# A change to a kernel

A Trainium2 kernel in raw Bass. Each change is traced through the code before it is run; then its result is given, and at the end why.

## The inputs

From the reference program:

~~~python
D_MODEL = 1024
BATCH = 1
SEQ = 256
DEPTH = 1
HEAD_DIM = 64
FOX_HEADS = D_MODEL // 2 // HEAD_DIM
RWKV_HEADS = D_MODEL // 2 // HEAD_DIM
FOX_WIDTH = FOX_HEADS * HEAD_DIM
RWKV_WIDTH = RWKV_HEADS * HEAD_DIM
D_MIX = FOX_WIDTH + RWKV_WIDTH
Q_BLOCK = 128
RMS_EPS = 1e-6
LNX_EPS = 64e-5
DECAY_LORA = max(32, int(round(1.8 * D_MODEL ** 0.5 / 32)) * 32)
ICLR_LORA = max(32, int(round(1.8 * D_MODEL ** 0.5 / 32)) * 32)
GATE_LORA = max(32, int(round(0.6 * D_MODEL ** 0.8 / 32)) * 32)
FOX_SPLITS = [FOX_WIDTH, FOX_WIDTH, FOX_WIDTH, FOX_WIDTH, FOX_HEADS, FOX_HEADS, FOX_HEADS]
RWKV_SPLITS = [RWKV_WIDTH, RWKV_WIDTH, RWKV_WIDTH, DECAY_LORA, ICLR_LORA, GATE_LORA]
FOX_COLS = sum(FOX_SPLITS)
RWKV_COLS = sum(RWKV_SPLITS)
D_IN_PROJ = FOX_COLS + RWKV_COLS
FORGET_BIAS_MEAN = 3.0
N_EXPERTS = 64
N_GROUPS = 8
TOPK_GROUPS = 4
TOP_K = 6
D_EXPERT = 256
D_SHARED = 256
ROUTED_SCALE = 2.5
EXPERT_BLOCK = 256
GROUP_HEADS = 4
N_GROUPS_2 = 4
N_IN = sum(IN_SIZES)
def setup_inputs(seed=0):
    out = dict(first_inputs(seed))
    for name, value in second_inputs(seed + 1).items():
        if name != "x":
            out[name + "_2"] = value
    return out
def setup_inputs(seed=0):
    import zlib
    import numpy as np
    out = dict(_drawn_inputs(seed))
    spreads = {}
    factors = {'fox_qn_g': 3.002,
     'fox_kn_g': 3.23,
     'rw_decay_up': 12.095,
     'mlstm_norm_2': 3.22,
     'hgrn_norm_2': 3.206,
     'ffn_conv_b_2': 8.0,
     'fox_on_g': 3.223,
     'rw_lnx_g': 3.026,
     'rw_lnx_b': 5.112}
    for name, (base, spread) in spreads.items():
        noise = np.random.default_rng([zlib.crc32(name.encode()), seed]).standard_normal(out[name].shape)
        drawn = base * np.exp(spread * noise) if base else spread * noise
        out[name] = jnp.asarray(drawn.astype(out[name].dtype))
    for name, factor in factors.items():
        out[name] = (out[name] * factor).astype(out[name].dtype)
    return out
~~~

## The kernel

This version passes the check below. Parts that the changes do not touch are left out, as marked.

~~~python
import math
from contextlib import ExitStack
import concourse.bass as bass
import numpy as np
from concourse import mybir
F32 = mybir.dt.float32
I32 = mybir.dt.int32
F32R = mybir.dt.float32r
ALU = mybir.AluOpType
ACT = mybir.ActivationFunctionType
AX = mybir.AxisListType
P = 128
T = 2
D = 1024
KT = D // P
BANK = 512
HD = 64
HEADS = 8
W1 = HEADS * HD
FOX_COLS = 4 * W1 + 3 * HEADS
# ... lines 21 to 50 left out
LEVELS = 7
def shape_constants():
# ... lines 53 to 56 left out
    c["ident"] = f(row == col)
# ... lines 58 to 62 left out
    c["wkv_mask"] = f(np.concatenate([strict, incl, strict, incl], 1))
    lv = []
    for level in range(LEVELS):
# ... lines 66 to 78 left out
    for level in range(LEVELS):
# ... lines 80 to 86 left out
    c["upper"] = f(np.concatenate([(row // (1 << level)) % 2 == 1 for level in range(LEVELS)], 1))
# ... lines 88 to 106 left out
CONST_0 = ("ident", "triu")
CONST_1 = ("mid", "causal", "wkv_mask", "level", "halves", "pairs")
CONST_2 = ("anti", "causal_t", "tril_strict", "level_t", "span", "upper", "neg_head", "bucket")
def build(nc, A, consts, out):
# ... lines 111 to 123 left out
    with ctx:
# ... lines 125 to 137 left out
        cst = {}
        for name in CONST_0:
            cst[name] = sb("c_" + name, list(consts[name].shape))
# ... lines 141 to 145 left out
        LATE_UNITS = 2 * KT
# ... lines 147 to 153 left out
        for name in CONST_1:
            cst[name] = sb("c_" + name, list(consts[name].shape), rw_stack)
# ... lines 156 to 164 left out
        with ExitStack() as before_heads:
            kv_prev = sb("kv_prev", [P, T, 2 * W1], before_heads)
            q_aug = sb("q_aug", [P, T, HEADS, AUG], before_heads)
            k_aug = sb("k_aug", [P, T, HEADS, AUG], before_heads)
# ... lines 169 to 172 left out
        ws = sb("ws", [P, 8, T * HEADS], side_stack)
        RT_, AT_, BT_, KTT_ = range(4)
# ... lines 175 to 180 left out
        forget_b = sb("forget_b", [P, HEADS], wkv_stack)
# ... lines 182 to 189 left out
        with ExitStack() as in_heads:
            q_augT = sb("q_augT", [AUG, HEADS, T * P], in_heads)
            k_augT = sb("k_augT", [AUG, HEADS, T * P], in_heads)
# ... lines 193 to 195 left out
        tilT = sb("tilT", [P, 4, 4, P], wkv_stack)
        gram = sb("gram", [P, HEADS, 4, P], wkv_stack)
        amat = sb("amat", [P, HEADS, P], wkv_stack)
        inv = sb("inv", [P, HEADS, P], wkv_stack)
        invT = tmp[:, :].rearrange("p (h c) -> p h c", h=HEADS)
# ... lines 201 to 217 left out
        for name in CONST_2:
            cst[name] = sb("c_" + name, list(consts[name].shape), par_stack)
# ... lines 220 to 322 left out
        bank = [ctx.enter_context(nc.psum_tensor(f"bank{i}", [P, BANK], F32)) for i in range(8)]
# ... lines 324 to 328 left out
        sc_mm = sem("sc_mm")
        sc_evac = sem("sc_evac")
# ... lines 331 to 377 left out
        wkv_w = sem("wkv_w")
        wkv_mm = sem("wkv_mm")
        wkv_upd = sem("wkv_upd")
# ... lines 381 to 463 left out
        def job(kind, w, lo, n, kt=KT, bias=None):
            dst = lambda slot: ring[:, slot, 0:kt * n].rearrange("p (k n) -> p k n", k=kt)
            parts = [(dst, A[w].rearrange("(k p) n -> p k n", p=P)[:, :, lo:lo + n])]
            if bias is not None:
                parts.append((lambda slot: ring[0:1, slot, KT * BANK:KT * BANK + n],
# ... lines 469 to 474 left out
        for lo, n in IN_JOBS:
# ... lines 476 to 489 left out
        ROW_OF = (gate1, mod[:, SH, :], mod[:, SC, :], mod[:, GT, :])
        N_ROWS = 2 * len(ROW_OF)
        outputs = {}
        for j, (kind, *_rest) in enumerate(jobs):
# ... lines 494 to 501 left out
            if j == J_OUT - 1:
                for i in range(N_ROWS):
# ... lines 504 to 529 left out
        def of_half(a, u, lo=0, n=UNIT):
            lo += u % 2 * UNIT
            return a[:, (IN2_SLOT + u // 2) % RING, lo:lo + n]
        def of_unit(a, u, lo=0, n=UNIT):
            lo += u % 2 * UNIT
            return a[:, (J_FFN + u // 2) % RING, lo:lo + n]
        def lin_bank(o):
            return o % 2 + 2 * (o in [outputs[(J_OUT + 1, t)] for t in range(T)]
                                or o in [outputs[(("row", i), 0)] for i in range(N_ROWS)])
        def after(j, t=0):
# ... lines 540 to 546 left out
        TP_TIL = TP_PROB + HEADS
# ... lines 548 to 552 left out
        SC_GRAM = 18
        SC_ROUTER = SC_GRAM + 21
# ... lines 555 to 559 left out
        SC_X = SC_HG + 3 * (LEVELS + 1)
# ... lines 561 to 567 left out
        TP_Y2 = TP_HG + LEVELS + 1
# ... lines 569 to 572 left out
        def slot(h):
            return 4 * (h % 2) + h // 2
        def wkv_count(t, level, g, which):
            base = t * (2 + 4 * (LEVELS - 1))
            return base + g + 1 if level == 0 else base + 2 + 4 * (level - 1) + 2 * which + g + 1
        block = ctx.enter_context(nc.Block())
        @block.sync
        def _(sp):
# ... lines 581 to 598 left out
            for u in range(LATE_UNITS):
# ... lines 600 to 604 left out
            sp.wait_ge(late_used, LATE_UNITS)
            stream(J_OUT, J_OUT + 1)
            sp.wait_ge(lin_mm, after(("row", N_ROWS - 1)))
# ... lines 608 to 643 left out
            for u in range(2 * N_IN2):
# ... lines 645 to 651 left out
                c = slice(u // 2 * BANK, (u // 2 + 1) * BANK)
# ... lines 653 to 674 left out
        def _(act):
            chain = [0]
            def link(ins):
                chain[0] += 1
                ins.then_inc(act_chain, 1)
                act.wait_ge(act_chain, chain[0])
# ... lines 681 to 703 left out
            for name in CONST_0:
                act.dma_start(cst[name][:, :], consts[name]).then_inc(const_loaded, 16)
# ... lines 706 to 744 left out
            for name in CONST_1:
                act.dma_start(cst[name][:, :], consts[name]).then_inc(par_loaded, 16)
# ... lines 747 to 764 left out
            rstd(fs[:, 8, 0:16], fs[:, 7, 0:16])
            act.wait_ge(lerp_done, 1)
            act.activation(z_rw[:, :, 1536:1600], z_rw[:, :, 1536:1600], ACT.Tanh)
            act.activation(z_rw[:, :, 1664:1824], z_rw[:, :, 1664:1824], ACT.Sigmoid).then_inc(rw_tanh, 1)
            for t in range(T):
                in_copy(J_KR, t)
            shift_group(2, J_KR)
            def low_rank_sigmoids(t):
                act.wait_ge(lora_in, 2 * t + 1)
                act.activation(logw[:, t, :], logw[:, t, :], ACT.Sigmoid).then_inc(rw_sig, 1)
                act.wait_ge(lora_in, 2 * t + 2)
                act.activation(iclr[:, t, :], iclr[:, t, :], ACT.Sigmoid).then_inc(rw_sig, 1)
            def decays(t):
                if t:
                    act.wait_ge(til_ready, t)
                act.wait_ge(sc_mm, SC_CUM[t] + 1)
                b = bank[6 + SC_CUM[t] % 2][:, :]
                act.activation(decay[:, 0, :], b, ACT.Exp)
                act.activation(decay[:, 1, :], b, ACT.Exp, scale=-1.0).then_inc(rw_exp, 1)
                act.wait_ge(logw_ready, 2 + t + 1)
                act.activation(y_rw[:, t, :], y_rw[:, t, :], ACT.Exp).then_inc(rw_exp, 1)
            late_n = [0]
            def scale_late(n):
                for u in range(late_n[0], late_n[0] + n):
                    act.wait_ge(ada_full[1 + u % 2], 16 * (u // 2 + 2))
                    act.activation(late_slot[u % 2], late_slot[u % 2], ACT.Copy,
                                   scale=small[:, KT + u % KT:KT + u % KT + 1]).then_inc(late_scaled, 1)
                late_n[0] += n
            for h in range(HEADS):
                act.wait_ge(negmax_ready, h + 1)
                if h >= 2:
                    act.wait_ge(tp_evac, TP_PROB + h - 1)
                act.activation(pr_sb[:, h % 2, 0:P], sc_sb[:, h % 2, 0:P], ACT.Exp,
                               bias=fs[:, 9, 2 * h:2 * h + 1], accum_out=fs[:, 10, 2 * h:2 * h + 1])
                act.activation(pr_sb[:, h % 2, P:3 * P], sc_sb[:, h % 2, P:3 * P], ACT.Exp,
                               bias=fs[:, 9, 2 * h + 1:2 * h + 2], accum_out=fs[:, 10, 2 * h + 1:2 * h + 2])\
                    .then_inc(prob_ready, 1)
                if h in (1, 2):
                    in_copy(J_VR, h - 1)
                    if h == 2:
                        shift_group(3, J_VR)
                elif h in (3, 4):
                    in_copy(J_G, h - 3)
                    low_rank_sigmoids(h - 3)
                    if h == 4:
                        rstd(ws[:, 1, :], ws[:, 0, :])
                elif h == 5:
                    act.wait_ge(lin_evac, after(J_G, 1))
                    act.activation(z_fox[:, :, 1536:2048], z_fox[:, :, 1536:2048], ACT.Sigmoid).then_inc(fox_sig, 1)
                elif h >= 6:
# ... lines 815 to 823 stand in the diff
                        act.wait_ge(lin_mm, after(("row", i)))
                        act.activation(ROW_OF[i // 2][:, i % 2 * BANK:(i % 2 + 1) * BANK],
                                       bank[lin_bank(outputs[(("row", i), 0)])][:, :], ACT.Copy).then_inc(lin_evac, 1)
                act.wait_ge(u_mm, 3 * t + 1)
                act.activation(rhs_u[:, 0, :], bank[2][:, :], ACT.Copy).then_inc(u_evac, 1)
                act.wait_ge(u_mm, 3 * t + 2)
                act.activation(rhs_u[:, 1, :], bank[3][:, :], ACT.Copy).then_inc(u_evac, 1)
# ... lines 831 to 837 stand in the diff
            act.dma_start(router_b[:, :], bcast(A["router_bias"])).then_inc(router_loaded, 16)
            act.dma_start(moe_idx[:, :], consts["moe_idx"]).then_inc(router_loaded, 16)
            squares([x[:, 1, :]], [xn[:, 1, :]])
            rstd(small[:, 18:20], small[:, 16:18])
            act.wait_ge(xn_ready, 4)
            for t in range(T):
                act.activation(xn_high[:, t, :], xn[:, t, :], ACT.Copy).then_inc(xn_high_made, 1)
            for i in range(2):
                act.dma_start(gain_of(i), bcast(A[GAINS[i]])).then_inc(first_gains, 16)
            act.wait_ge(sc_mm, SC_ROUTER + 1)
            act.activation(score[:, :, :], bank[6 + SC_ROUTER % 2][:, 0:T * EXPERTS].rearrange("p (t e) -> p t e", t=T),
                           ACT.Sigmoid).then_inc(router_sig, 1)
            for t in range(T):
                act.wait_ge(gu_mm, t + 1)
                act.activation(silu_g[:, t, :], bank[4 + t][:, 0:D_E], ACT.Silu).then_inc(gate_act, 1)
            for t in range(T):
                act.wait_ge(actT_mm, t + 1)
                act.activation(act_eT[:, t, :, :], bank[6 + t][:, 0:D_E].rearrange("p (k c) -> p k c", c=P),
                               ACT.Copy).then_inc(actT_copied, 1)
            def gathered(step, dst):
                for h in range(2):
                    act.wait_ge(gather_mm, step * 2 + h + 1)
                    act.activation(dst[:, 2 * h:2 * h + 2, :, :],
                                   bank[6 + h][:, :].rearrange("p (k s c) -> p k s c", k=2, s=2), ACT.Copy)\
                        .then_inc(gather_copied, 1)
            def move_odd():
                act.activation(hg_first[:, :, 1, :], hg_first[:, :, 2, :], ACT.Copy).then_inc(odd_moved, 1)
            gathered(0, hg_first[:, :, 0:3:2, :])
            act.wait_ge(gu_mm, 2)
            gathered(1, hg_last)
            act.wait_ge(gather_copied, 2)
            move_odd()
            act.wait_ge(tables_ready, 1)
            tail = act.value_load(tail_i[0:1, 0:1], min_val=1, max_val=MAX_TAIL)
            with act.Fori(0, QUADS) as i:
                for parity in range(2):
                    p = i * 2 + parity
                    act.wait_ge(gu_mm, p + 3)
                    act.activation(silu_g[:, 0, :], bank[4][:, 0:D_E], ACT.Silu).then_inc(gate_act, 1)
                    if parity == 0:
                        gathered(p + 2, hg_first[:, :, 0:3:2, :])
                    else:
                        act.wait_ge(gather_copied, i * 4 + 6)
                        move_odd()
                        gathered(p + 2, hg_last)
                    act.wait_ge(actT_mm, p + 3)
                    act.activation(act_eT[:, 0, :, :], bank[5][:, 0:D_E].rearrange("p (k c) -> p k c", c=P),
                                   ACT.Copy).then_inc(actT_copied, 1)
                    act.wait_ge(spread_mm, p + 3)
                    for h in range(2):
# ... lines 888 to 917 left out
            for name in CONST_2:
                act.dma_start(cst[name][:, :], consts[name]).then_inc(p2_loaded, 16)
# ... lines 920 to 995 left out
            for level in range(LEVELS + 1):
# ... lines 997 to 1048 left out
            def x_high(t):
                for g in range(2):
                    act.wait_ge(tp_evac, TP_FF + 2 * t + g + 1)
                    c = (slice(None), slice(4 * g, 4 * g + 4), slice(t * P, (t + 1) * P))
# ... lines 1053 to 1102 left out
        def _(pe):
# ... lines 1104 to 1131 left out
            def transposes(items):
# ... lines 1133 to 1136 left out
                for (lo, hi, rows, src) in items:
                    m = src.shape[0]
                    mm = pe.transpose(bank[4 + n % 2][0:rows, lo:hi], src, cst["ident"][0:m, 0:m])
                mm.then_inc(tp_mm, 1)
            def score_bank():
                n = sc_n[0]
                sc_n[0] += 1
                if n >= 2:
                    pe.wait_ge(sc_evac, n - 1)
                return bank[6 + n % 2]
# ... lines 1147 to 1178 left out
            b = score_bank()
            pe.matmul(b[:, 0:8], cst["triu"][:, :], fs[:, 5, 0:8], start=True, stop=True)
            pe.matmul(b[:, 8:16], cst["triu"][:, :], fs[:, 5, 8:16], start=True, stop=False)
# ... lines 1182 to 1185 left out
            for aug in (q_aug, k_aug):
                for hp in range(HEADS // 2):
# ... lines 1188 to 1190 left out
            def scores(h):
                b = score_bank()
# ... lines 1193 to 1195 left out
            def attend(h):
# ... lines 1197 to 1199 left out
                c = slice(h * HD, (h + 1) * HD)
# ... lines 1201 to 1206 left out
                transposes([(0, P, P, z_rw[:, t, 1536:1664]), (P, 2 * P, P, z_rw[:, t, 1664:1792]),
                            (2 * P, 3 * P, GATE_R - P, z_rw[:, t, 1792:1824])])
            def low_rank_products(t):
                c = slice(t * P, (t + 1) * P)
                pe.wait_ge(par_loaded, 16 * (11 + len(CONST_1)))
                pe.wait_ge(tp_evac, TP_LORA + 2)
                pe.matmul(score_bank()[:, :], loraT[0:HD, 0, c], lora_up[0:HD, :], start=True, stop=True)\
                    .then_inc(sc_mm, 1)
                pe.matmul(score_bank()[:, :], loraT[HD:P, 0, c], lora_up[HD:P, :], start=True, stop=True)\
                    .then_inc(sc_mm, 1)
                b = score_bank()
                pe.matmul(b[:, :], loraT[:, 1, c], gate_up[:, 0, :], start=True, stop=False)
                pe.matmul(b[:, :], loraT[0:GATE_R - P, 2, c], gate_up[0:GATE_R - P, 1, :], start=False, stop=True)\
                    .then_inc(sc_mm, 1)
            def decay_sums(t):
                pe.wait_ge(par_loaded, 16 * (11 + len(CONST_1)))
                pe.wait_ge(logw_ready, t + 1)
                pe.matmul(score_bank()[:, :], cst["mid"][:, :], logw[:, t, :], start=True, stop=True)\
                    .then_inc(sc_mm, 1)
            def tile_decay():
                b = score_bank()
                for pair in range(4):
                    c = slice(pair * P, (pair + 1) * P)
                    pe.matmul(b[:, pair:pair + 1], logw[:, 0, c], cst["halves"][:, 0:1], start=True, stop=False)
                    mm = pe.matmul(b[:, pair:pair + 1], logw[:, 1, c], cst["halves"][:, 1:2], start=False, stop=True)
                mm.then_inc(sc_mm, 1)
            def beside_head(h):
                if h == 0:
                    pe.wait_ge(rw_tanh, 1)
                    for t in range(T):
                        low_rank_transposes(t)
                elif h in (1, 2):
                    dense_tile(J_VR, h - 1, xTk)
                elif h in (3, 4):
                    dense_tile(J_G, h - 3, xTk)
                if h in (2, 3):
                    low_rank_products(h - 2)
                if h in (5, 6):
                    decay_sums(h - 5)
                elif h == 7:
                    tile_decay()
            scores(0)
            for h in range(HEADS):
                if h + 1 < HEADS:
                    scores(h + 1)
                beside_head(h)
                attend(h)
            for t in range(T):
                pe.wait_ge(til_ready, t + 1)
# ... lines 1256 to 1269 stand in the diff
                        lo = HD * g
# ... lines 1271 to 1282 stand in the diff
                            mm = pe.matmul(bank[6 + g][:, i * P:(i + 1) * P], gram[:, h, 0, :], inv[:, h, :],
                                           start=True, stop=True)
                        mm.then_inc(wkv_mm, 1)
# ... lines 1286 to 1292 stand in the diff
                                pe.wait_ge(late_used, KT * (i // 4 + 1))
                            pe.wait_ge(lin_evac, o - 1)
                            pe.matmul(bank[lin_bank(o)][:, :], ones_pp[:, :], ada_sums[:, i * BANK:(i + 1) * BANK],
                                      start=True, stop=True).then_inc(lin_mm, 1)
                        pe.wait_ge(wkv_w, step + 1)
# ... lines 1298 to 1304 stand in the diff
                        mm.then_inc(wkv_mm, 1)
                pe.wait_ge(wkv_upd, 2 * LEVELS * (t + 1))
                if t:
                    pe.wait_ge(state_ready, 1)
                V = lambda h: z_rw[:, t, 1024 + h * HD:1024 + (h + 1) * HD]
                def with_state(b, i):
                    if t == 0:
                        return
                    for pair in range(4):
                        pe.matmul(b[:, pair * P:(pair + 1) * P], tilT[:, pair, i, :], stateT[:, pair, :],
                                  start=(pair == 0), stop=False, skip_group_check=True)
                if t:
                    pe.wait_ge(lin_evac, after(("row", N_ROWS - 1)))
                else:
                    pe.wait_ge(pv_evac, 1)
                    pe.wait_ge(lerp_done, 4)
                with_state(bank[2], AT_)
                for h in range(HEADS):
                    c = slice(h * HD, (h + 1) * HD)
                    mm = pe.matmul(bank[2][:, c], gram[:, slot(h), 2, :], V(h), start=(t == 0), stop=True,
                                   skip_group_check=True)
                mm.then_inc(u_mm, 1)
                pe.wait_ge(u_evac, 3 * t + 1)
                for h in range(HEADS):
                    c = slice(h * HD, (h + 1) * HD)
                    mm = pe.matmul(bank[3][:, c], invT[:, slot(h), :], rhs_u[:, 0, c], start=True, stop=True)
                mm.then_inc(u_mm, 1)
                pe.wait_ge(u_evac, 3 * t + 2)
                with_state(bank[2], RT_)
                for h in range(HEADS):
                    c = slice(h * HD, (h + 1) * HD)
                    pe.matmul(bank[2][:, c], gram[:, slot(h), 1, :], rhs_u[:, 1, c], start=(t == 0), stop=False,
                              skip_group_check=True)
                    mm = pe.matmul(bank[2][:, c], gram[:, slot(h), 3, :], V(h), start=False, stop=True,
                                   skip_group_check=True)
                mm.then_inc(u_mm, 1)
                if t == 0:
                    b = score_bank()
                    for pair in range(4):
                        c = slice(pair * P, (pair + 1) * P)
                        pe.matmul(b[:, c], til(BT_, 0)[:, c], rhs_u[:, 1, c], start=True, stop=False)
                        mm = pe.matmul(b[:, c], til(KTT_, 0)[:, c], z_rw[:, 0, 1024 + pair * P:1024 + (pair + 1) * P],
                                       start=False, stop=True)
                    mm.then_inc(sc_mm, 1)
            for half in range(2):
                if half:
                    pe.wait_ge(y_ready, 1)
                for t in range(T):
                    transposes([(i * P, (i + 1) * P, P, xn[:, t, (4 * half + i) * P:(4 * half + i + 1) * P])
                                for i in range(4)])
# ... lines 1355 to 1362 left out
            b = score_bank()
# ... lines 1364 to 1369 left out
            pe.wait_ge(sc_evac, SC_ROUTER + 1)
# ... lines 1371 to 1378 left out
            b = score_bank()
            for t in range(T):
                pe.matmul(b[0:EXPERTS, t * P:(t + 1) * P], mask[:, t, :], cst["ident"][:, :], start=True, stop=True)
            pe.matmul(b[0:EXPERTS, 2 * P:3 * P], mask[:, 0, :], cst["triu"][:, :], start=True, stop=True)
            pe.matmul(b[0:EXPERTS, 3 * P:4 * P], mask[:, 1, :], cst["triu"][:, :], start=True, stop=False)
            pe.matmul(b[0:EXPERTS, 3 * P:4 * P], mask[:, 0, :], ones_pp[:, :], start=False, stop=True).then_inc(sc_mm, 1)
            b = score_bank()
            for t in range(T):
                mm = pe.transpose(b[0:EXPERTS, t * P:(t + 1) * P], wts[:, t, :], cst["ident"][:, :])
            mm.then_inc(sc_mm, 1)
            pe.wait_ge(routed, 2)
            b = score_bank()
            pe.matmul(b[0:EXPERTS, 0:1], cst["triu"][0:EXPERTS, 0:EXPERTS], rc[0:EXPERTS, 0:1], start=True, stop=True)
            pe.matmul(b[:, 1:2], ones_pp[0:EXPERTS, :], rc[0:EXPERTS, 0:1], start=True, stop=True).then_inc(sc_mm, 1)
            pe.wait_ge(routed, 3)
            b = score_bank()
            for t in range(T):
                tok = slice(t * P, (t + 1) * P)
                c = slice(t * NC, (t + 1) * NC)
                pe.matmul(b[:, c], rankT[:, tok], of_chunk[:, 0, :], start=True, stop=False)
                pe.matmul(b[:, c], ones_pp[0:EXPERTS, :], of_chunk[:, 1, :], start=False, stop=True)
                c = slice((2 + t) * NC, (3 + t) * NC)
                pe.matmul(b[:, c], wtsT[:, tok], of_chunk[:, 0, :], start=True, stop=True)
            pe.matmul(b[0:1, 4 * NC:5 * NC], expert_no, of_chunk[:, 0, :], start=True, stop=True).then_inc(sc_mm, 1)
            pe.wait_ge(sc_evac, SC_ROUTE + 4)
            for t in range(T):
                pe.wait_ge(act_made, t + 1)
                for i in range(D_E // P):
                    mm = pe.transpose(bank[6 + t][:, i * P:(i + 1) * P], act_e[:, t, i * P:(i + 1) * P],
                                      cst["ident"][:, :])
# ... lines 1409 to 1417 left out
            CHUNKS = (slice(0, CS), slice(CS, 2 * CS))
# ... lines 1419 to 1428 left out
            def put_transpose(p, parity):
                pe.wait_ge(actT_copied, p + 2)
                for t in range(T):
                    mm = pe.transpose(bank[5][:, (2 + t) * P:(3 + t) * P], put[:, parity, t, :], cst["ident"][:, :])
# ... lines 1433 to 1458 left out
            def act_transposes():
                for k in range(D_E // P):
                    mm = pe.transpose(bank[5][:, k * P:(k + 1) * P], act_e[:, 0, k * P:(k + 1) * P],
                                      cst["ident"][:, :])
# ... lines 1463 to 1569 left out
            pe.matmul(bank[2][0:GH, 0:3 * P], rel[:, :], cst["bucket"][:, :], start=True, stop=True).then_inc(rel_mm, 1)
            pe.wait_ge(ml_logf, 1)
            b = score_bank()
            pe.matmul(b[:, 0:GH], cst["triu"][:, :], ms[:, 3, 0:GH], start=True, stop=True)
            pe.matmul(b[:, GH:2 * GH], cst["triu"][:, :], ms[:, 3, GH:2 * GH], start=True, stop=False)
# ... lines 1575 to 1578 left out
            def pair_transposes(lo):
                transposes([((2 * pair + t) * P, (2 * pair + t + 1) * P, P, z2[:, t, lo + pair * P:lo + (pair + 1) * P])
                            for pair in range(2) for t in range(T)])
# ... lines 1582 to 1587 left out
            for t in range(T):
                mm = pe.transpose(bank[4 + n % 2][:, t * GH:(t + 1) * GH], e_row[0:GH, 1, t * P:(t + 1) * P],
                                  cst["ident"][0:GH, 0:GH])
# ... lines 1591 to 1594 left out
            def weights(h):
                pe.matmul(score_bank()[:, 0:2 * P], cst["neg_head"][:, h * P:(h + 1) * P], e_row[0:GH, 1, :],
                          start=True, stop=True).then_inc(sc_mm, 1)
                b = score_bank()
# ... lines 1599 to 1601 left out
            def weighted(h):
                pe.wait_ge(w_ready, h + 1)
                c = slice(h * (HD + 1), (h + 1) * (HD + 1))
# ... lines 1605 to 1619 left out
            def moba_scores(h):
                b = score_bank()
                pe.matmul(b[:, 0:P], head_of(qT2, h, 0, P), head_of(kT2, h, 0, P), start=True, stop=False)
                pe.matmul(b[:, 0:P], cst["anti"][:, :], hankel[:, h, P:2 * P], start=False, stop=True)
                pe.matmul(b[:, P:3 * P], head_of(qT2, h, P, 2 * P), head_of(kT2, h), start=True, stop=False)
                pe.matmul(b[:, P:3 * P], cst["anti"][:, :], hankel[:, h, :], start=False, stop=True).then_inc(sc_mm, 1)
            def moba_attend(h):
# ... lines 1627 to 1629 left out
                c = slice(h * HD, (h + 1) * HD)
# ... lines 1631 to 1642 left out
            for level in range(LEVELS + 1):
                b = score_bank()
                if level < LEVELS:
                    span = cst["span"][:, level * P:(level + 1) * P]
                    spans = (span, span)
                else:
                    spans = (cst["tril_strict"][:, :], cst["triu"][:, :])
# ... lines 1650 to 1654 left out
                transposes([((2 * pair + t) * P, (2 * pair + t + 1) * P, P, hg[:, HS, t, pair * P:(pair + 1) * P])
                            for pair in range(2) for t in range(T)])
                keys_values_part(2 * level + 1)
                pe.wait_ge(tp_evac, TP_HG + level + 1)
                for parity in range(2):
                    b = score_bank()
                    r = slice(HD * parity, HD * parity + HD)
                    for pair in range(2):
                        if level < LEVELS:
                            for t in range(T):
                                i = 2 * pair + t
                                f = fT[r, pair, t * P:(t + 1) * P]
                                mm = pe.matmul(b[:, i * P:(i + 1) * P], f, f, start=True, stop=True)
                        else:
                            mm = pe.matmul(b[:, pair * P:(pair + 1) * P], fT[r, pair, 0:P], fT[r, pair, P:2 * P],
                                           start=True, stop=True)
                    mm.then_inc(sc_mm, 1)
            pe.wait_ge(sc_evac, SC_HG + 3 * (LEVELS + 1))
            pe.wait_ge(o_used, 2)
            for h in range(GH):
                c = slice(h * HD, (h + 1) * HD)
# ... lines 1676 to 1711 left out
            def cross_scores(h):
                b = score_bank()
# ... lines 1714 to 1781 left out
        def _(pool):
            n = [0]
            def link(ins):
                n[0] += 1
                ins.then_inc(pool_chain, 1)
                pool.wait_ge(pool_chain, n[0])
# ... lines 1788 to 1801 left out
            for u in range(LATE_UNITS):
# ... lines 1803 to 1817 left out
        def _(dve):
            chain = [0]
            def link(ins):
                chain[0] += 1
                ins.then_inc(vec_chain, 1)
                dve.wait_ge(vec_chain, chain[0])
# ... lines 1824 to 1840 left out
            def heads(ap, n=HEADS):
                return ap.rearrange("p (h d) -> p h d", d=HD)
            def per_head(ap, n=HEADS):
# ... lines 1844 to 1884 left out
            dve.sem_inc(sc_evac, 1)
# ... lines 1886 to 1914 left out
            for dst in (q_augT, k_augT):
                for hp in range(HEADS // 2):
# ... lines 1917 to 1930 left out
            def masked_scores(h):
# ... lines 1932 to 1935 left out
                dve.tensor_tensor(sc_sb[:, h % 2, :], bank[6 + n % 2][:, 0:3 * P], cst["causal"][:, :], ALU.add)\
                    .then_inc(sc_evac, 1)
                dve.wait_ge(sc_evac, n + 1)
# ... lines 1939 to 1949 left out
            def low_rank_sums(t):
# ... lines 1951 to 1954 left out
                dve.sem_inc(sc_evac, 1)
# ... lines 1956 to 1958 left out
                dve.sem_inc(sc_evac, 1)
                dve.sem_inc(lora_in, 1)
                dve.wait_ge(sc_mm, n + 3)
                dve.tensor_copy(gate[:, t, :], b(2)).then_inc(sc_evac, 1)
            def key_norms():
                dve.wait_ge(lerp_done, 3)
                for t in range(T):
                    link(dve.tensor_tensor(til(AT_, t), K(t), rwp[:, KK_, :], ALU.mult))
                    link(dve.tensor_tensor(til(RT_, t), til(AT_, t), til(AT_, t), ALU.mult))
                    link(dve.tensor_reduce(ws[:, 0, 8 * t:8 * t + 8], heads(til(RT_, t)), AX.X, ALU.add))
# ... lines 1969 to 1975 left out
            def keys_and_bonus(t):
                dve.wait_ge(rstd_done, rstd_n[0])
                dve.wait_ge(rw_sig, 2 * t + 2)
                kk = til(AT_, t)
                link(dve.scalar_tensor_tensor(heads(kk), heads(kk), -1.0, per_head(ws[:, 1, 8 * t:8 * t + 8]),
                                              ALU.mult, ALU.mult))
                link(dve.scalar_tensor_tensor(til(BT_, t), kk, -1.0, iclr[:, t, :], ALU.mult, ALU.mult))
                link(dve.scalar_tensor_tensor(iclr[:, t, :], iclr[:, t, :], -1.0, rwp[:, KA_, :], ALU.add, ALU.mult))
                link(dve.scalar_tensor_tensor(K(t), iclr[:, t, :], 1.0, K(t), ALU.add, ALU.mult))
                link(dve.tensor_tensor(til(RT_, t), R(t), K(t), ALU.mult))
                link(dve.tensor_tensor(til(RT_, t), til(RT_, t), rwp[:, RK_, :], ALU.mult))
                link(dve.tensor_reduce(ws[:, 3, 8 * t:8 * t + 8], heads(til(RT_, t)), AX.X, ALU.add))
            def shifted_decay(t):
# ... lines 1989 to 1991 left out
                dve.sem_inc(sc_evac, 1)
            def decayed(t):
                link(dve.tensor_tensor(til(RT_, t), R(t), decay[:, 0, :], ALU.mult))
                link(dve.tensor_tensor(til(BT_, t), til(BT_, t), decay[:, 1, :], ALU.mult))
                link(dve.tensor_tensor(til(KTT_, t), K(t), decay[:, 1, :], ALU.mult))
                dve.wait_ge(rw_exp, 2 * t + 2)
                link(dve.tensor_tensor(til(AT_, t), til(AT_, t), y_rw[:, t, :], ALU.mult))
# ... lines 1999 to 2007 left out
            masked_scores(3)
            low_rank_sums(0)
            prob_copy(2)
            key_norms()
            masked_scores(4)
            low_rank_sums(1)
            prob_copy(3)
            masked_scores(5)
            for t in range(T):
                log_decay(t)
            prob_copy(4)
            keys_and_bonus(0)
            masked_scores(6)
            prob_copy(5)
            keys_and_bonus(1)
            shifted_decay(0)
            masked_scores(7)
            prob_copy(6)
            decayed(0)
            prob_copy(7)
            shifted_decay(1)
            decayed(1)
            dve.wait_ge(lerp_done, 4)
            dve.wait_ge(rw_exp, 5)
            dve.sem_inc(sc_evac, 1)
            def head_outputs():
                dve.wait_ge(prob_ready, HEADS)
                link(dve.reciprocal(fs[:, 11, 0:16], fs[:, 10, 0:16]))
                dve.wait_ge(pv_mm, HEADS)
                inv_sum = fs[:, 11, 0:16].rearrange("p (h t) -> p t h", t=T)
                for t in range(T):
                    o = xn[:, t, 0:W1]
                    link(dve.tensor_tensor(heads(o), heads(bank[2 + t][:, :]), per_head(inv_sum[:, t, :]), ALU.mult))
                    link(dve.tensor_tensor(head_sq, o, o, ALU.mult))
                    link(dve.tensor_reduce(fs[:, 5, 8 * t:8 * t + 8], heads(head_sq), AX.X, ALU.add))
                dve.sem_inc(pv_evac, 1)
                link(dve.tensor_scalar(fs[:, 5, 0:16], fs[:, 5, 0:16], 1.0 / HD, RMS_EPS, ALU.mult, ALU.add))
                dve.reciprocal(fs[:, 5, 0:16], fs[:, 5, 0:16]).then_inc(inv_var, 1)
                rstd_n[0] += 1
            def head_gates(t):
                dve.wait_ge(rstd_done, rstd_n[0])
                dve.wait_ge(fox_sig, 1)
                o = xn[:, t, 0:W1]
                link(dve.tensor_tensor(heads(o), heads(o), per_head(fs[:, 6, 8 * t:8 * t + 8]), ALU.mult))
                link(dve.tensor_tensor(o, o, fxp[:, 2, :], ALU.mult))
                link(dve.tensor_tensor(o, o, z_fox[:, t, 1536:2048], ALU.mult))
            level_mask = lambda l: cst["level"][:, l * P:(l + 1) * P].unsqueeze(1).broadcast_to([P, 4, P])
            ident4 = cst["ident"][:, :].unsqueeze(1).broadcast_to([P, 4, P])
            four = lambda b: b[:, :].rearrange("p (i c) -> p i c", i=4)
            for t in range(T):
# ... lines 2058 to 2089 stand in the diff
                    if t == 0 and level == 1:
                        head_outputs()
                    elif t == 0 and 2 <= level <= 3:
                        head_gates(level - 2)
                if t == 0:
                    n = base + HEADS + 2
                    dve.wait_ge(sc_mm, n + 1)
                    for pair in range(4):
                        link(dve.scalar_tensor_tensor(stateT[:, pair, :], bank[6 + n % 2][:, pair * P:(pair + 1) * P],
                                                      ws[:, 2, pair:pair + 1], cst["pairs"][:, :], ALU.mult, ALU.mult))
                    dve.sem_inc(sc_evac, 1)
                    dve.sem_inc(state_ready, 1)
            def mixed_half(half):
                for t in range(T):
                    tp_copy(xT[:, 4 * half:4 * half + 4, t * P:(t + 1) * P], P, BANK)
            for t in range(T):
                if t:
                    mixed_half(0)
                dve.wait_ge(u_evac, 3 * t + 3)
                y = y_rw[:, t, :]
                link(dve.tensor_reduce(ws[:, 4, 8 * t:8 * t + 8], heads(y), AX.X, ALU.add))
                link(dve.tensor_scalar(ws[:, 4, 8 * t:8 * t + 8], ws[:, 4, 8 * t:8 * t + 8], 1.0 / HD, None, ALU.mult))
                link(dve.tensor_tensor(heads(y), heads(y), per_head(ws[:, 4, 8 * t:8 * t + 8]), ALU.subtract))
                link(dve.tensor_tensor(iclr[:, t, :], y, y, ALU.mult))
                link(dve.tensor_reduce(ws[:, 0, 8 * t:8 * t + 8], heads(iclr[:, t, :]), AX.X, ALU.add))
            rsqrt_mean(ws[:, 0, :], ws[:, 0, :], HD, LNX_EPS)
            for t in range(T):
                y = y_rw[:, t, :]
                link(dve.tensor_tensor(heads(y), heads(y), per_head(ws[:, 1, 8 * t:8 * t + 8]), ALU.mult))
                link(dve.tensor_tensor(y, y, rwp[:, LG, :], ALU.mult))
                link(dve.tensor_tensor(y, y, rwp[:, LB, :], ALU.add))
                link(dve.tensor_tensor(heads(iclr[:, t, :]), heads(z_rw[:, t, 1024:1536]),
                                       per_head(ws[:, 3, 8 * t:8 * t + 8]), ALU.mult))
                link(dve.tensor_tensor(y, y, iclr[:, t, :], ALU.add))
                link(dve.tensor_tensor(xn[:, t, W1:2 * W1], y, gate[:, t, :], ALU.mult))
            dve.sem_inc(y_ready, 1)
            mixed_half(1)
            dve.wait_ge(gain_loaded[1], 16)
            dve.wait_ge(lin_evac, after(("row", N_ROWS - 1)))
            link(dve.scalar_tensor_tensor(mod[:, SC, :], mod[:, SC, :], 1.0, gain[:, 1, :], ALU.add, ALU.mult))
            for j in range(2):
                for t in range(T):
                    o = outputs[(J_OUT + j, t)]
                    c = slice(j * BANK, (j + 1) * BANK)
                    dve.wait_ge(lin_mm, o + 1)
                    dve.tensor_tensor(xn[:, t, c], bank[lin_bank(o)][:, :], gate1[:, c], ALU.mult).then_inc(lin_evac, 1)
                    dve.wait_ge(lin_evac, o + 1)
                    link(dve.tensor_tensor(x[:, t, c], x[:, t, c], xn[:, t, c], ALU.add))
            def sum_squares(dst, src):
                link(dve.tensor_tensor_reduce(tmp[:, :], src, src, 1.0, 0.0, ALU.mult, ALU.add, dst))
# ... lines 2140 to 2159 left out
            dve.sem_inc(sc_evac, 1)
# ... lines 2161 to 2177 left out
            for t in range(T):
                for g in range(GROUPS):
                    c = slice(g * GROUP_SIZE, (g + 1) * GROUP_SIZE)
# ... lines 2181 to 2219 left out
            dve.sem_inc(sc_evac, 1)
            dve.wait_ge(sc_mm, n + 2)
            link(dve.tensor_copy(wtsT[:, :], bank[6 + (n + 1) % 2][0:EXPERTS, 0:T * P]))
            dve.sem_inc(sc_evac, 1)
# ... lines 2224 to 2226 left out
            dve.sem_inc(sc_evac, 1)
# ... lines 2228 to 2230 left out
            link(dve.tensor_copy(of_chunk[:, 0, 0:EXPERTS], cst["ident"][0:EXPERTS, 0:EXPERTS]))
# ... lines 2232 to 2247 left out
            dve.sem_inc(sc_evac, 1)
# ... lines 2249 to 2285 left out
            def y_remainder(h):
                c = slice(h * BANK, (h + 1) * BANK)
# ... lines 2288 to 2328 left out
            for t in range(T):
                for h in range(2):
                    c = slice(h * BANK, (h + 1) * BANK)
# ... lines 2332 to 2360 left out
            for i in range(2):
                k = slice(4 * i, 4 * i + 4)
# ... lines 2363 to 2382 left out
            dve.sem_inc(sc_evac, 1)
# ... lines 2384 to 2410 left out
            for h in range(GH):
# ... lines 2412 to 2416 left out
                dve.tensor_tensor(sc2[:, h % 2, 0:2 * P], a[:, 0:2 * P], cst["causal_t"][:, 0:2 * P], ALU.add)
                link(dve.tensor_tensor(sc2[:, h % 2, 2 * P:3 * P], a[:, P:2 * P], cst["causal_t"][:, 2 * P:3 * P], ALU.add))
                dve.sem_inc(sc_evac, 1)
# ... lines 2420 to 2426 left out
                dve.sem_inc(sc_evac, 1)
# ... lines 2428 to 2488 left out
            for h in range(GH):
# ... lines 2490 to 2494 left out
                dve.sem_inc(sc_evac, 1)
# ... lines 2496 to 2517 left out
            for level in range(LEVELS + 1):
# ... lines 2519 to 2521 left out
                if level < LEVELS:
                    link(dve.scalar_tensor_tensor(fs2, hg[:, QK, :, :], cst["upper"][:, level:level + 1],
# ... lines 2524 to 2527 left out
                if level < LEVELS:
# ... lines 2529 to 2532 left out
                dve.sem_inc(sc_evac, 1)
# ... lines 2534 to 2537 left out
                for parity in range(2):
# ... lines 2539 to 2541 left out
                    if level < LEVELS:
                        mask = cst["level_t"][:, level * P:(level + 1) * P].unsqueeze(1).broadcast_to([P, 4, P])
                        dst = a if level == 0 else tmp[:, 0:BANK].rearrange("p (i c) -> p i c", i=4)
                        link(dve.tensor_tensor(dst, four(b), mask, ALU.mult))
# ... lines 2546 to 2549 left out
                    dve.sem_inc(sc_evac, 1)
# ... lines 2551 to 2586 left out
            for h in range(CH):
# ... lines 2588 to 2592 left out
                dve.sem_inc(sc_evac, 1)
                c = slice(T * h, T * h + T)
# ... lines 2595 to 2628 left out
            def act_split_low(i):
                dve.wait_ge(act_high_made, i + 1)
                c = slice(2 * i, 2 * i + 2)
                dve.tensor_tensor(act_low[:, c, :], actT[:, c, :], act_high[:, c, :].bitcast(F32), ALU.subtract)\
                    .then_inc(act_low_made, 1)
            def x_low(t, g):
                dve.wait_ge(x_high_made, 1 + 2 * t + g + 1)
                c = (slice(None), slice(4 * g, 4 * g + 4), slice(t * P, (t + 1) * P))
# ... lines 2637 to 2703 left out
~~~

## The check

Each version is built for the chip and then run in the instruction-level simulator with its race detector on. The run must end, and the outputs must be finite and agree with the reference within bounds. A version can fail by a data race, a semaphore race, a deadlock, NaN or inf, wrong values, a read of memory that it has not written, or a refusal by the build. The simulator fills memory that was never written with NaN and refuses most reads of bytes that still belong to an earlier tile. The race detector takes semaphore waits and drains, with what follows from them, as order. Queue order serves between TensorE's matmuls and transposes, except in the row-tile case below; on another engine it does not order a compute instruction's write after an earlier compute instruction's read, whatever the distance. It also counts as data races, when nothing orders them, two engines on one PSUM bank and 32-partition quadrant, reads included; two matmuls from different row tiles of one tiling mode into one bank and quadrant; and two Pool instructions in which different Q7 cores both read or both write the same 16 partitions, the cores being counted from each operand's start partition. A wait on an engine's compute instruction covers its earlier compute instructions. Most reads of SBUF or PSUM bytes last written under another tensor's name are refused, padding included.

## Change 1, to the kernel above

~~~diff
--- before.py
+++ after.py
@@ -815,9 +815,9 @@
                     decays(h - 6)
             act.wait_ge(sc_mm, SC_CUM[2] + 1)
             act.activation(ws[:, 2, 0:4], bank[6 + SC_CUM[2] % 2][:, 0:4], ACT.Exp).then_inc(rw_exp, 1)
-            scale_late(2)
+            scale_late(6)
             rstd(fs[:, 6, 0:16], fs[:, 5, 0:16])
-            scale_late(LATE_UNITS - 6)
+            scale_late(LATE_UNITS - 8)
             for t in range(T):
                 if t:
                     for i in range(N_ROWS):
@@ -831,7 +831,7 @@
                 act.wait_ge(u_mm, 3 * t + 3)
                 act.activation(y_rw[:, t, :], bank[2][:, :], ACT.Copy).then_inc(u_evac, 1)
                 if t == 0:
-                    scale_late(4)
+                    scale_late(2)
             rstd(ws[:, 1, :], ws[:, 0, :])
             act.wait_ge(y_ready, 1)
             act.dma_start(router_w[:, :, :], A["router_w"].rearrange("(p k) n -> p k n", p=P)).then_inc(router_loaded, 16)
@@ -1256,14 +1256,6 @@
                 for pair in range(4):
                     transposes([(i * P, (i + 1) * P, P, til(i, t)[:, pair * P:(pair + 1) * P]) for i in range(4)])
                 pe.wait_ge(tp_evac, TP_TIL + 4 * t + 4)
-                for h in range(HEADS):
-                    lo = HD * (h % 2)
-                    tt = lambda i, n=1: tilT[lo:lo + HD, h // 2, i:i + n, :]
-                    b = score_bank()
-                    pe.matmul(b[:, 0:P], tt(BT_), tt(AT_), start=True, stop=True)
-                    pe.matmul(b[:, P:2 * P], tt(BT_), tt(RT_), start=True, stop=True)
-                    pe.matmul(b[:, 2 * P:3 * P], tt(KTT_), tt(AT_), start=True, stop=True)
-                    pe.matmul(b[:, 3 * P:4 * P], tt(KTT_), tt(RT_), start=True, stop=True).then_inc(sc_mm, 1)
                 for g in range(2):
                     b = score_bank()
                     for i in range(4):
@@ -1271,12 +1263,26 @@
                         mm = pe.matmul(b[:, i * P:(i + 1) * P], tilT[lo:lo + HD, i, AT_, :],
                                        tilT[lo:lo + HD, i, BT_, :], start=True, stop=True)
                     mm.then_inc(sc_mm, 1)
+                for g in range(2):
+                    lo = HD * g
+                    for pair in range(4):
+                        tt = lambda i: tilT[lo:lo + HD, pair, i, :]
+                        b = score_bank()
+                        pe.matmul(b[:, 0:P], tt(BT_), tt(AT_), start=True, stop=True)
+                        pe.matmul(b[:, P:2 * P], tt(BT_), tt(RT_), start=True, stop=True)
+                        pe.matmul(b[:, 2 * P:3 * P], tt(KTT_), tt(AT_), start=True, stop=True)
+                        pe.matmul(b[:, 3 * P:4 * P], tt(KTT_), tt(RT_), start=True, stop=True).then_inc(sc_mm, 1)
+                    pe.wait_ge(wkv_w, LEVELS * t * 2 + g + 1)
+                    for i in range(4):
+                        mm = pe.matmul(bank[4 + g][:, i * P:(i + 1) * P], amat[:, 4 * g + i, :], cst["ident"][:, :],
+                                       start=True, stop=True)
+                    mm.then_inc(wkv_mm, 1)
                 if t == 0:
                     pe.wait_ge(lin_evac, after(J_G, 1))
                 else:
                     pe.wait_ge(u_evac, 3)
-                for level in range(LEVELS):
-                    for g in range(2 if level else 0):
+                for level in range(1, LEVELS):
+                    for g in range(2):
                         pe.wait_ge(wkv_upd, (LEVELS * t + level) * 2 + g - 1)
                         for i in range(4):
                             h = 4 * g + i
@@ -1286,7 +1292,7 @@
                     for g in range(2):
                         slots = range(4 * g, 4 * g + 4)
                         step = (LEVELS * t + level) * 2 + g
-                        if t and 1 <= level <= N_ROWS // 2:
+                        if t and level <= N_ROWS // 2:
                             i = 2 * (level - 1) + g
                             o = outputs[(("row", i), 0)]
                             if i % 4 == 0:
@@ -1298,7 +1304,7 @@
                         for i, h in enumerate(slots):
                             mm = pe.matmul(bank[4 + g][:, i * P:(i + 1) * P], amat[:, h, :], invT[:, h, :],
                                            start=True, stop=True)
-                        if 0 < level < LEVELS - 1:
+                        if level < LEVELS - 1:
                             for i, h in enumerate(slots):
                                 mm = pe.matmul(bank[g][:, i * P:(i + 1) * P], invT[:, h, :], amat[:, h, :],
                                                start=True, stop=True)
@@ -2058,32 +2064,36 @@
                 for pair in range(4):
                     tp_copy(tilT[:, pair, :, :], P, BANK)
                 base = SC_GRAM + 11 * t
-                for h in range(HEADS):
-                    n = base + h
+                for g in range(2):
+                    hs = slice(4 * g, 4 * g + 4)
+                    n = base + g
                     dve.wait_ge(sc_mm, n + 1)
-                    dve.tensor_tensor(gram[:, slot(h), :, :], four(bank[6 + n % 2]),
-                                      cst["wkv_mask"][:, :].rearrange("p (i c) -> p i c", i=4), ALU.mult)\
-                        .then_inc(sc_evac, 1)
-                for level in range(LEVELS):
+                    link(dve.tensor_tensor(amat[:, hs, :], four(bank[6 + n % 2]), level_mask(0), ALU.mult))
+                    dve.sem_inc(sc_evac, 1)
+                    link(dve.tensor_tensor(inv[:, hs, :], amat[:, hs, :], ident4, ALU.add))
+                    dve.sem_inc(wkv_w, 1)
+                for g in range(2):
+                    for h in range(4 * g, 4 * g + 4):
+                        n = base + 2 + h
+                        dve.wait_ge(sc_mm, n + 1)
+                        dve.tensor_tensor(gram[:, h, :, :], four(bank[6 + n % 2]),
+                                          cst["wkv_mask"][:, :].rearrange("p (i c) -> p i c", i=4), ALU.mult)\
+                            .then_inc(sc_evac, 1)
+                    dve.wait_ge(sc_evac, base + 2 + 4 * g + 4)
+                    dve.wait_ge(wkv_mm, wkv_count(t, 0, g, 1))
+                    link(dve.tensor_tensor(invT[:, 4 * g:4 * g + 4, :], four(bank[4 + g]), ident4, ALU.add))
+                    dve.sem_inc(wkv_upd, 1)
+                for level in range(1, LEVELS):
                     for g in range(2):
                         hs = slice(4 * g, 4 * g + 4)
-                        if level == 0:
-                            n = base + HEADS + g
-                            dve.wait_ge(sc_mm, n + 1)
-                            link(dve.tensor_tensor(amat[:, hs, :], four(bank[6 + n % 2]), level_mask(0), ALU.mult))
-                            dve.sem_inc(sc_evac, 1)
-                            link(dve.tensor_tensor(inv[:, hs, :], amat[:, hs, :], ident4, ALU.add))
-                            link(dve.tensor_copy(invT[:, hs, :], ident4))
-                            dve.sem_inc(wkv_w, 1)
-                        else:
-                            dve.wait_ge(wkv_mm, wkv_count(t, level, g, 0))
-                            dve.tensor_tensor(amat[:, hs, :], four(bank[6 + g]), level_mask(level), ALU.mult)\
-                                .then_inc(wkv_w, 1)
+                        dve.wait_ge(wkv_mm, wkv_count(t, level, g, 0))
+                        dve.tensor_tensor(amat[:, hs, :], four(bank[6 + g]), level_mask(level), ALU.mult)\
+                            .then_inc(wkv_w, 1)
                     for g in range(2):
                         hs = slice(4 * g, 4 * g + 4)
                         dve.wait_ge(wkv_mm, wkv_count(t, level, g, 1))
                         ins = dve.tensor_tensor(invT[:, hs, :], invT[:, hs, :], four(bank[4 + g]), ALU.add)
-                        if 0 < level < LEVELS - 1:
+                        if level < LEVELS - 1:
                             ins = dve.tensor_tensor(inv[:, hs, :], inv[:, hs, :], four(bank[g]), ALU.add)
                         link(ins)
                         dve.sem_inc(wkv_upd, 1)
~~~

### Trace

1. Hunks in order.
- ACT, before the t loop: `scale_late(2)` becomes 6, and `LATE_UNITS - 6` becomes `LATE_UNITS - 8`.
- ACT, end of t=0: `scale_late(4)` becomes 2.
- TensorE: the eight-head gram loop before the two raw `amat` products is removed.
- TensorE: after those products, a g loop issues four grams by pair, waits on `wkv_w`, and multiplies `amat` by `ident` into `bank[4 + g]`. The level loop starts at 1.
- TensorE: the conditions `1 <= level` and `0 < level` lose their lower bounds.
- VectorE: `amat`/`inv` come first. Then, per g, come four gram masks, a `sc_evac` wait, `invT` from `bank[4 + g]` and a `wkv_upd` increment. Levels run 1 to 6.

2. Late units. `LATE_UNITS = 2 * KT` = 16. The old split is 2+10+4 = 16 and the new one 6+8+2 = 16. `late_n` runs 0→6→14→16, so each `ada_full` threshold still follows u. Could TensorE need units that ACT has not scaled? The row products run only at t=1 and want `late_used` at 8, then 16. The last two units are scaled right after the t=0 `y_rw` copy, before ACT turns to t=1. `scale_late` waits only on `ada_full`. The consumer lines of the late stream are left out, but the printed order puts every unit before the t=1 waits.

3. Slots. `slot(h)` is 4*(h%2)+h//2. The new loop uses pair and g, head 2*pair+g, which is slot 4g+pair. VectorE writes `gram[:, h]` for h from 4g to 4g+3 with n = base+2+h. TensorE issues the same sequence: n = base+2+4g+pair. The mapping agrees.

4. Score counts. At t=0 base = 18: raw products n=18,19; grams n=20..27; state product n=28, equal to `base + HEADS + 2`. At t=1 base = 29: raw 29,30; grams 31..38. Eleven per t=0 as before. The self-wait `base + 2 + 4 * g + 4` at t=0, g=0 is 24, meaning n=18..23 are evacuated, which is right. For g=1 it is 28.

5. `wkv_mm`. `wkv_count(0,0,g,1)` = g+1, and the new `ident` products increment once each: 1, 2. Level 1 then gives 3,4 (which=0) and 5,6 (which=1), as the function says. At t=1 the base is 26, and 2+4*6 = 26 increments were made at t=0.
`wkv_w`: level 0 gives 14t+1, 14t+2. TensorE waits `LEVELS * t * 2 + g + 1`, the same. Level 6, g=1 waits 14t+14.
`wkv_upd`: two per level, 14 per t, matching `2 * LEVELS * (t + 1)`. No deadlock appears.

6. Values of level 0. Formerly `amat`.T @ `invT` with `invT` = identity was added to `invT`. Now `amat`.T @ `ident` is added to `ident4`. The result is equal. Operands are 128-partition SBUF tiles into PSUM with start=True, and the VectorE sum takes one PSUM input. These are legal.

7. `bank[4 + g]` is written earlier, before the `lin_evac`/`u_evac` waits. Were those waits protecting it? `lin_bank` yields only 0..3. Banks 4 and 5 previously held the tilT transposes, whose copies are covered by `pe.wait_ge(tp_evac, TP_TIL + 4 * t + 4)`. At t=1 the level 6 reads of t=0 are covered by `wkv_upd` 14. That closes banks 4 and 5.

8. Row tiles. Raw n=19 uses partitions 64..127 into bank 7, and gram n=21 uses 0..63 into bank 7. `score_bank` for n=21 waits `sc_evac` ≥ 20, so n=19 is evacuated. Likewise n=24 (upper rows) into bank 6 waits for 23, past n=22. Ordered.

9. Reuse of `amat`, `inv`, `gram`, `invT` at t=1. VectorE writes them after `sc_mm` 30 or later, and MATMULs complete in program order by the Trainium skill's TensorE page, so all t=0 readers are finished. Ordered.

10. Banks 6 and 7 at level 1. These are both score banks and the target of `pe.matmul(bank[6 + g][:, i * P:(i + 1) * P], gram[:, h, 0, :], inv[:, h, :]`. That write does not go through `score_bank()`, so it has no `sc_evac` wait. Its only gate is `pe.wait_ge(wkv_upd, (LEVELS * t + level) * 2 + g - 1)`. For t=0, level=1, g=0 the threshold is 1.
In the old order VectorE raised `wkv_upd` to 1 after all eight gram masks and both raw evacuations, so the threshold implied that banks 6 and 7 were empty. In the new order the first `dve.sem_inc(wkv_upd, 1)` comes at the end of g=0, before the masks of n=24..27.

11. Does another wait order it? TensorE by hand: gram n=26 goes into bank 6 after `sc_evac` ≥ 25. Gram n=27 goes into bank 7 after `sc_evac` ≥ 26, which covers evacuation of n=0..25 only. Next, `wkv_w` ≥ 2 was met before any gram mask. Four `ident` products go into bank 5. `lin_evac` ≥ `after(J_G, 1)` concerns copies made by ACT beside heads 3 and 4, long past. Then `wkv_upd` ≥ 1 is already met, because VectorE had to pass it to evacuate n=24 and 25. The level 1, g=0 product then writes bank 6.
VectorE reads n=26 from bank 6 in `dve.tensor_tensor(gram[:, h, :, :], four(bank[6 + n % 2]), ...)`. It signals this with `sc_evac` = 27, which TensorE has not waited for. No chain joins that read to the write.

12. Same place at t=1: base = 29, last gram n=38 in bank 6. TensorE waits `sc_evac` ≥ 37 for it, so n=37 and 38 may both be pending. `u_evac` ≥ 3 is an old event, and the threshold 14+1 = 15 is met after g=0. The write to bank 6 can even replace n=38 before it is read. The g=1 write to bank 7 waits for `wkv_upd` 2 or 16, after all masks, and is ordered.

13. The PSUM page of the Trainium skill says that a TensorE write and a VectorE read on one bank and quadrant must be semaphore-guarded, since the hardware neither arbitrates nor stalls. Here both the bank conflict and the write after read lack a guard, over all 128 partitions.

14. Weighing. Counts, slots and values agree, and no cycle was found. The unordered access is bank 6 at t=0, level 1, g=0: TensorE's write against VectorE's mask of n=26. It rests on printed lines and recurs at t=1. Damaged `gram` values could follow from it, but the race is met first. The forecast is a data race.

Verdict before the run: it fails with a data race (chance of passing: 4 in 100).

### Result

The version failed with a data race.

~~~text
PsumBankConflict: PSUM bank conflict (core 0): DVE READ(bank6) and the earlier PE WRITE(bank6) both use PSUM bank 6, partitions 0-31, and nothing orders them: the earlier instruction is PE instruction #384 and engine DVE is only synchronized with PE instructions through #375.
Prior Instruction I-1758 :  PE Matmult wait:S[wkv_upd]>=1 out=[dt.float32@bank6_set:[[512, 128], [1, 128]]] in=[dt.float32@inv_set:[[1024, 128], [1, 128]], dt.float32@gram_set:[[4096, 128], [1, 128]]] start_tensor_calc=True stop_tensor_calc=True tile_size=(128, 128) tile_position=(0, 0) 
Current Instruction I-5790 : DVE TensorTensor wait:S[sc_mm]>=27 out=[dt.float32@gram_set+3072:[[4096, 128], [1, 512]]] in=[dt.float32@bank6_set:[[512, 128], [1, 512]], dt.float32@c_wkv_mask_set:[[512, 128], [1, 512]]] op=AluOpType.mult  update:S[sc_evac]++1
~~~

## Trying a fix

Steps 10 and 11 found this. PE #384 is the first level 1 product, past `wkv_upd` >= 1. The DVE read is the mask of n=26, synchronized only through its last gram matmul #375. TensorE must wait for all eight masks. `sc_evac` counts them, at t=1 too.

~~~diff
--- before.py
+++ after.py
@@ -1282,4 +1282,5 @@
                 else:
                     pe.wait_ge(u_evac, 3)
+                pe.wait_ge(sc_evac, SC_GRAM + 11 * t + 2 + HEADS)
                 for level in range(1, LEVELS):
                     for g in range(2):
~~~

The wait asks for 28 at t=0 and 39 at t=1, exactly the counts after masks n=27 and n=38, so banks 6 and 7 are empty before level 1. VectorE reaches them from gram and `ident` products issued earlier, so no cycle arises. The next `sc_evac` increment follows a later score product. The remaining risk is a fault that this race hid, such as the left-out late stream with its new split; the printed counts agree. Chance of passing: 90 in 100.

The patched version passed the check.

The run confirms that the fault is cured and that no other shows in the simulator; the patched version was not run on a chip. "TensorE must wait for all eight masks" is too strong at t=0: bank 6 needs 27, and 28 adds mask n=27. At t=1 n=38 uses bank 6, so 39 is exact. Given up is level 1's start beside the last masks; the rest of the change stays.

## Why change 1 failed

In the kernel before the change `wkv_upd` first rose after every mask and raw evacuation of the tile, so its threshold for level 1, g=0 also implied that banks 6 and 7 were empty.

The rule is in the Trainium skill's PSUM page and in the message: two engines on one bank and quadrant need order. By that page an overlap raises `PSUM_COLLISION`; by the code, an early write replaces the gram before it is masked. A chip would be exposed to both (not run).

The trace in hindsight. Steps 10 and 11 decided it, and both hold. The result confirms the t=0 race. The t=1 repeat in step 12 follows from the code, but the failing run stopped before it; the patched version waits for 39 there. That version also bears out steps 2 to 9 on counts, slots, values and the absence of a deadlock, in the simulator only. Step 2 rested partly on left-out lines for the consumer of the late stream.

To carry over. When a consumer's increment is moved ahead of some of its PSUM reads, list every write gated only by that semaphore, and check that another wait covers the last tile read from each bank, above all for writes that bypass the bank allocator's own wait.
